# A change to a kernel

A Trainium2 kernel in Tile for eight cores. Each change is traced through the code before it is run; then its result is given, and at the end why.

## The inputs

From the reference program:

~~~python
D_MODEL = 1024
BATCH = 1
SEQ = 1024
DEPTH = 2
CHUNK = 64
Q_BLOCK = 128
N_MIXERS = 2
BRANCH_WIDTH = D_MODEL
IN_WIDTH = 4 * BRANCH_WIDTH
SB_HEADS = 16
SB_HEAD_DIM = BRANCH_WIDTH // SB_HEADS
DIFF_HEADS = 8
DIFF_HEAD_DIM = BRANCH_WIDTH // (2 * DIFF_HEADS)
N_DIFF_LAYERS = DEPTH // N_MIXERS
ALIBI_MAX_EXP = 8.0
RMS_EPS = 1e-6
NEG_INF = -1e30
kernel_name = "hybrid_stickbreak_diffattn_adaln_trunk"
_drawn_inputs = setup_float32
def setup_float32(seed: int = 0) -> dict:
    key = jax.random.key(0)
    ks = jax.random.split(key, 12)
    d = D_MODEL
    f = jnp.float32
    x = jax.random.normal(ks[0], (BATCH, SEQ, d), f)
    c = jax.random.normal(ks[1], (BATCH, d), f)
    w_ada = jax.random.normal(ks[2], (DEPTH, d, 3 * d), f) * (0.5 * d ** -0.5)
    b_ada = jax.random.normal(ks[3], (DEPTH, 3 * d), f) * 0.01
    g_pre = 1.0 + 0.1 * jax.random.normal(ks[4], (DEPTH, d), f)
    g_post = 1.0 + 0.1 * jax.random.normal(ks[5], (DEPTH, d), f)
    w_in = jax.random.normal(ks[6], (DEPTH, d, IN_WIDTH), f) * d ** -0.5
    w_out = jax.random.normal(ks[7], (DEPTH, BRANCH_WIDTH, d), f) * BRANCH_WIDTH ** -0.5
    diff_lambda = 0.1 * jax.random.normal(ks[8], (N_DIFF_LAYERS, 4, DIFF_HEAD_DIM), f)
    diff_subln = 1.0 + 0.1 * jax.random.normal(ks[9], (N_DIFF_LAYERS, 2 * DIFF_HEAD_DIM), f)
    return {"x": x, "c": c, "w_ada": w_ada, "b_ada": b_ada, "g_pre": g_pre, "g_post": g_post,
            "w_in": w_in, "w_out": w_out, "diff_lambda": diff_lambda, "diff_subln": diff_subln}
def setup_float32(seed=0):
    import zlib
    import numpy as np
    out = dict(_drawn_inputs(seed))
    spreads = {}
    factors = {'b_ada': 3.234}
    for name, (base, spread) in spreads.items():
        noise = np.random.default_rng([zlib.crc32(name.encode()), seed]).standard_normal(out[name].shape)
        drawn = base * np.exp(spread * noise) if base else spread * noise
        out[name] = __import__('jax').numpy.asarray(drawn.astype(out[name].dtype))
    for name, factor in factors.items():
        out[name] = (out[name] * factor).astype(out[name].dtype)
    return out
def setup_inputs():
    return {k: jnp.asarray(v).astype(jnp.bfloat16) for k, v in setup_float32(0).items()}
~~~

## The kernel

This version passes the check below.

~~~python
import math
import ml_dtypes
import numpy as np
import concourse.bass as bass
import concourse.tile as tile
from concourse import mybir
ALL = ("core_a", "core_b", "hbm")
AF = mybir.ActivationFunctionType
OP = mybir.AluOpType
BF = mybir.dt.bfloat16
FH = mybir.dt.float16
F32 = mybir.dt.float32
GROUPS = [list(range(8))]
EPS = 1e-6
PIECES = ((0, 2), (2, 1), (3, 1))
LAM_INIT = 0.8 - 0.6 * math.exp(-0.3)
def input_shard_spec():
    return {
        "w_ada": (None, None, ALL),
        "b_ada": (None, ALL),
    }
def _constants(nc):
    eye = np.eye(128, dtype=np.float32)
    r = np.arange(128)
    strict = np.where(r[:, None] >= r[None, :], -1e30, 0.0).astype(np.float32)
    cb = np.concatenate([eye, strict, np.ones((128, 128), np.float32)], axis=1).astype(ml_dtypes.bfloat16)
    later = np.where(r[:, None] >= r[None, :], -8.0, 0.0)
    ch = np.concatenate([later, np.full((128, 128), -8.0)], axis=1).astype(np.float16)
    pair = (r[:, None] % 32 == r[None, :] % 32).astype(np.float32)
    cf = np.concatenate([eye, pair], axis=1)
    m = np.arange(1024)
    dist = np.abs(m[None, :] - 896 - r[:, None]).astype(np.float64)
    hidden = (m[None, :] >= 960) & (r[:, None] < 64)
    tab = np.stack([np.where(hidden, -1e30, -8.0 * 2.0 ** -(h + 1) * dist) for h in range(8)])
    tab = tab.reshape(1024, 1024).astype(np.float32)
    return (
        nc.inline_tensor(cb, "const_bf"),
        nc.inline_tensor(ch, "const_fh"),
        nc.inline_tensor(cf, "const_f32"),
        nc.inline_tensor(tab, "const_alibi"),
    )
def weave(a, b, na=1, nb=1):
    a, b = iter(a), iter(b)
    live = [True, True]
    while any(live):
        for t, (g, n) in enumerate(((a, na), (b, nb))):
            for _ in range(n):
                if live[t]:
                    try:
                        next(g)
                    except StopIteration:
                        live[t] = False
        yield
def chain(*gens):
    for g in gens:
        yield from g
def run(g):
    for _ in g:
        pass
def idle(n):
    for _ in range(n):
        yield
def kernel(tc, ins, outs):
    nc = tc.nc
    eng = mybir.EngineType
    from contextlib import ExitStack
    with ExitStack() as es:
        pools = (
            es.enter_context(tc.tile_pool(name="one", bufs=1)),
            es.enter_context(tc.tile_pool(name="wk", bufs=2)),
            es.enter_context(tc.tile_pool(name="wk3", bufs=5)),
            es.enter_context(tc.tile_pool(name="big", bufs=2, space=bass.MemoryType.PSUM)),
            es.enter_context(tc.tile_pool(name="sm", bufs=4, space=bass.MemoryType.PSUM)),
        )
        with tc.manual_schedule(engines={eng.SP}):
            _body(tc, nc, ins, outs, *pools)
def _body(tc, nc, ins, outs, one, wk, wk3, big_p, sm_p):
    eng = mybir.EngineType
    manual = tc.manual_schedule(engines={eng.PE, eng.Activation})
    manual.__enter__()
    out = outs[0]
    x, c = ins["x"], ins["c"]
    w_in, w_out = ins["w_in"], ins["w_out"]
    cbf_d, cfh_d, cf32_d, alibi_d = _constants(nc)
    def big(dt=F32, shape=(128, 2, 512)):
        return big_p.tile(list(shape), dt, tag="big", name="big")
    def sm(shape, dt=F32):
        return sm_p.tile(list(shape), dt, tag="sm", name="sm")
    SYNC = mybir.DependencyInfo(mybir.DependencyClass.Sync, mybir.DependencyReason.DATA)
    def after(ins_, dep):
        tc.add_manual_dep(ins_.ins, dep.ins.name, SYNC, reason="keep bulk loads behind the exchange")
    ld = nc.sync.dma_start
    nc.scalar.preload_act_table_set("natural_log_exp_and_others")
    c_sb = one.tile([128, 8], BF, name="c_sb")
    nc.scalar.dma_start(out=c_sb[:], in_=c[:, :].rearrange("o (p k) -> p (o k)", k=8))
    bada = one.tile([1, 2, 384], BF, name="bada")
    nc.scalar.dma_start(out=bada[:], in_=ins["b_ada"][:, :].unsqueeze(0))
    wada = [one.tile([128, 8, 384], BF, tag="wada", name="wada0"), None]
    for k in range(0, 8, 4):
        nc.scalar.dma_start(
            out=wada[0][:, k : k + 4, :], in_=ins["w_ada"][0].rearrange("(p k) c -> p k c", k=8)[:, k : k + 4, :]
        )
    pid = nc.sync.partition_id()
    xo = one.tile([128, 1024], BF, name="xo")
    ld(
        out=xo[:],
        in_=x[0].rearrange("(q r f) c -> q r f c", q=4, r=8)[:, bass.ds(pid, 1), :, :].rearrange("q r f c -> (q r) f c"),
    )
    vec = one.tile([32, 128], BF, name="vec")
    ld(out=vec[0:16, :], in_=ins["g_pre"][:, :].rearrange("l (c p) -> (l c) p", p=128))
    ld(out=vec[16:32, :], in_=ins["g_post"][:, :].rearrange("l (c p) -> (l c) p", p=128))
    cbf = one.tile([128, 384], BF, name="cbf")
    ld(out=cbf[:], in_=cbf_d[:, :])
    ident_t = one.tile([128, 128], BF, name="ident")
    nc.gpsimd.memset(ident_t[:], 1.0)
    nc.gpsimd.affine_select(
        out=ident_t[:],
        in_=ident_t[:],
        pattern=[[-1, 128]],
        compare_op=OP.is_equal,
        fill=0.0,
        base=0,
        channel_multiplier=1,
    )
    win = [one.tile([128, 8, 4, 128], BF, name=f"win{l}") for l in range(2)]
    def load_win(l, m):
        return ld(
            out=win[l][:, :, m, :],
            in_=w_in[l, :, bass.ds(pid * 128 + m * 1024, 128)].rearrange("(k p) c -> p k c", p=128),
        )
    win_k = load_win(0, 1)
    wout = [one.tile([128, 8, 1024], BF, name="wout0"), None]
    cfh = one.tile([128, 256], FH, name="cfh")
    cf32 = one.tile([128, 256], F32, name="cf32")
    alibi = one.tile([128, 1024], F32, name="alibi")
    lamv = one.tile([128, 4, 64], BF, name="lamv")
    gsub_c = one.tile([128, 1], BF, name="gsub_c")
    def load_wout1():
        wout[1] = one.tile([128, 8, 1024], BF, tag="hw", name="wout1")
        ld(out=wout[1][:], in_=w_out[1].rearrange("(k p) c -> p k c", p=128))
    ident, strict, ones = ident_t[:], cbf[:, 128:256], cbf[:, 256:384]
    later8, ones8 = cfh[:, 0:128], cfh[:, 128:256]
    ident_f, pair_f = cf32[:, 0:128], cf32[:, 128:256]
    eps = one.tile([128, 1], F32, name="eps")
    nc.gpsimd.memset(eps[:], EPS)
    one_bf = one.tile([1, 1], BF, name="one_bf")
    nc.gpsimd.memset(one_bf[:], 1.0)
    def sigmoid_to(dst, src, tmp):
        nc.scalar.activation(out=tmp, in_=src, func=AF.Exp, scale=-1.0)
        nc.vector.tensor_scalar(tmp, tmp, 1.0, 1e30, OP.add, OP.min)
        nc.vector.reciprocal(dst, tmp)
    ce = one.tile([128, 8], F32, name="ce")
    sigmoid_to(ce[:], c_sb[:], ce[:])
    cond = one.tile([128, 8], BF, name="cond")
    after(win_k, nc.vector.tensor_tensor(cond[:], ce[:], c_sb[:], OP.mult))
    gv = one.tile([128, 32], F32, name="gv")
    svec, shvec, gate = [None, None], [None, None], [None, None]
    def ada(l):
        acc = [sm([128, 1])[:] for _ in range(3)]
        for k in range(8):
            for t in range(3):
                nc.tensor.matmul(
                    acc[t], wada[l][:, k, t * 128 : (t + 1) * 128], cond[:, k : k + 1], start=k == 0, stop=False
                )
            if k == 3:
                yield
        for t in range(3):
            nc.tensor.matmul(acc[t], bada[0:1, l, t * 128 : (t + 1) * 128], one_bf[:], start=False, stop=True)
        mine = one.tile([128, 3], F32, name=f"adamine{l}")
        for t in range(3):
            ada.evac = nc.vector.tensor_copy(mine[:, t : t + 1], acc[t])
        ac = one.tile([128, 8, 3], F32, name=f"adac{l}")
        with tc.collective(replica_groups=GROUPS, shared_outs=[ac[:]], sems=1) as cc:
            inc = cc.remote_dma_broadcast_einops(ac[:], mine[:], remote_sem=cc.sems[0], repeat="R p t -> S p R t")
            cc.wait_inc(cc.sems[0], inc, acquire=[ac[:]])
        ada_all[l] = ac[:].rearrange("p r t -> p (r t)")
        yield
        if l:
            scale_vec(l)
    ada_all = [None, None]
    def scale_vec(l):
        flat = ada_all[l]
        s = one.tile([128, 8], F32, name=f"s{l}")
        nc.vector.scalar_tensor_tensor(s[:], flat[:, 8:16], 1.0, gv[:, l * 8 : l * 8 + 8], OP.add, OP.mult)
        svec[l], shvec[l] = s, flat[:, 0:8]
        g = one.tile([128, 8], F32, name=f"gg{l}")
        nc.vector.tensor_tensor(g[:], flat[:, 16:24], gv[:, 16 + l * 8 : 24 + l * 8], OP.mult)
        gate[l] = g
    def rstd_to(dst, src, scale, e=None):
        nc.scalar.activation(out=dst, in_=src, func=AF.Ln, scale=scale, bias=(e or eps)[:])
        nc.scalar.activation(out=dst, in_=dst, func=AF.Exp, scale=-0.5)
    def per_ch(v):
        return v.unsqueeze(2).broadcast_to([128, 8, 64])
    h0 = one.tile([128, 2, 8, 2, 8, 32], BF, name="h0T", tag="hw")
    hT = [[h0[:, h] for h in range(2)], [None] * 3]
    def send_rows(cc, sem, dst, src):
        inc = 0
        for q in range(dst.shape[2]):
            inc += cc.remote_dma_broadcast_einops(
                dst[:, :, q, :, :], src[:, :, q * 32 : q * 32 + 32], remote_sem=sem, repeat="R p c f -> S p c R f"
            )
        return inc
    def gather_rows(dst, src):
        with tc.collective(replica_groups=GROUPS, shared_outs=[dst], sems=1) as cc:
            inc = send_rows(cc, cc.sems[0], dst, src)
            cc.wait_inc(cc.sems[0], inc, acquire=[dst])
    xoT = one.tile([128, 8, 128], F32, name="xoT")
    junk0 = wk.tile([128, 1024], BF, tag="th", name="junk")
    ss0 = one.tile([128, 1], F32, name="ss0")
    rs0 = one.tile([128, 1], F32, name="rs0")
    nc.scalar.activation(out=junk0[:], in_=xo[:], func=AF.Square, accum_out=ss0[:])
    rstd_to(rs0[:], ss0[:], 1.0 / 1024)
    xn = one.tile([128, 1024], BF, name="xn")
    nc.vector.tensor_scalar(xn[:], xo[:], rs0[:], None, OP.mult)
    g = ada(0)
    next(g)
    next(g)
    pt = sm([128, 8, 128], BF)
    for k in range(8):
        nc.tensor.transpose(pt[:, k, :], xn[:, k * 128 : (k + 1) * 128], ident)
    pgv = sm([128, 32], BF)
    nc.tensor.transpose(pgv[:], vec[:], ident[0:32, 0:32])
    nc.vector.tensor_copy(gv[:], pgv[:])
    scale_vec(0)
    ptr = sm([128, 8, 128], BF)
    for k in range(8):
        nc.tensor.transpose(ptr[:, k, :], xo[:, k * 128 : (k + 1) * 128], ident)
    after(load_win(0, 0), ada.evac)
    hs0 = [one.tile([128, 8, 64], BF, name=f"hs0{h}") for h in range(2)]
    tm = wk.tile([128, 8, 64], F32, name="t")
    nc.vector.tensor_tensor(tm[:], pt[:, :, 0:64], per_ch(svec[0][:]), OP.mult)
    mod = nc.vector.tensor_tensor(hs0[0][:], tm[:], per_ch(shvec[0]), OP.add)
    for k in range(8):
        nc.scalar.activation(
            out=hs0[1][:, k, :],
            in_=pt[:, k, 64:128],
            func=AF.Identity,
            scale=svec[0][:, k : k + 1],
            bias=shvec[0][:, k : k + 1],
        )
    with tc.collective(replica_groups=GROUPS, shared_outs=hT[0], sems=2) as cc:
        incs = [send_rows(cc, cc.sems[h], hT[0][h], hs0[h][:]) for h in range(2)]
        for h in range(2):
            cc.wait_inc(cc.sems[h], incs[h], acquire=[hT[0][h]])
    after(load_win(0, 3), mod)
    load_win(0, 2)
    ld(out=cfh[:], in_=cfh_d[:, :])
    with tc.issue_after(mod.ins):
        nc.vector.tensor_copy(xoT[:], ptr[:])
    run(g)
    qT = [one.tile([128, 1024], BF, name=f"qT{l}") for l in range(2)]
    kT = [one.tile([128, 1024], BF, name=f"kT{l}") for l in range(2)]
    vv = [one.tile([128, 8, 128], BF, name=f"vv{l}") for l in range(2)]
    gz0 = [one.tile([128, 512], F32, name=f"gz0{h}") for h in range(2)]
    zboth = one.tile([128, 2, 512], F32, name="zc", tag="z")
    zc = [zboth[:, h] for h in range(2)]
    def bulk_loads():
        wada[1] = one.tile([128, 8, 384], BF, tag="wada", name="wada1")
        src1 = ins["w_ada"][1].rearrange("(p k) c -> p k c", k=8)
        after(ld(out=wada[1][:], in_=src1), inproj_qk.first)
        ld(out=wout[0][:], in_=w_out[0].rearrange("(k p) c -> p k c", p=128))
        for m in range(4):
            load_win(1, m)
        ld(out=cf32[:], in_=cf32_d[:, :])
        ld(out=alibi[:], in_=alibi_d[bass.ds(pid * 128, 128), :])
        ld(out=lamv[:], in_=ins["diff_lambda"][0].partition_broadcast(128))
        ld(out=gsub_c[:], in_=ins["diff_subln"][0].unsqueeze(1))
    def inproj_qk(l, h):
        r0, n = (PIECES[h][0] * 256, PIECES[h][1] * 256) if l else (h * 512, 512)
        cols = slice(r0, r0 + n)
        for m in (1, 0):
            ps = sm([128, n])
            for k in range(8):
                mm = nc.tensor.matmul(ps[:], win[l][:, k, m, :], hT[l][h][:, k, :, :, :], start=k == 0, stop=k == 7)
                inproj_qk.first = inproj_qk.first or mm
                if k % 2 == 1:
                    yield
            if m == 1:
                nc.scalar.copy(kT[l][:, cols], ps[:])
            else:
                nc.vector.tensor_copy(qT[l][:, cols], ps[:])
    inproj_qk.first = None
    def inproj0_vz(h):
        ps = sm([128, 512])
        for k in range(8):
            nc.tensor.matmul(ps[:], win[0][:, k, 3, :], hT[0][h][:, k, :, :, :], start=k == 0, stop=k == 7)
            if k % 2 == 1:
                yield
        nc.scalar.activation(out=gz0[h][:], in_=ps[:], func=AF.Softplus, scale=-1.0)
        nc.vector.tensor_copy(zc[h], ps[:])
        ps = sm([128, 4, 128])
        for i in range(4):
            for k in range(8):
                nc.tensor.matmul(
                    ps[:, i, :], hT[0][h][:, k, i // 2, 4 * (i % 2) : 4 * (i % 2) + 4, :], win[0][:, k, 2, :], start=k == 0, stop=k == 7
                )
            yield
        nc.vector.tensor_copy(vv[0][:, 4 * h : 4 * h + 4, :], ps[:])
    def gates0(h):
        nc.scalar.activation(out=gz0[h][:], in_=gz0[h][:], func=AF.Exp, scale=-1.0)
        nc.gpsimd.tensor_tensor(gz0[h][:], gz0[h][:], zc[h], OP.mult)
    class Stick:
        def __init__(self, h):
            self.h, self.q0, self.nj = h, 512 * h, 4 * (h + 1)
            self.off = [max(0, 128 * j - self.q0) for j in range(self.nj)] + [512]
            sp = one.tile([128, self.nj, 2, 512], FH, name=f"sp{h}", tag="spb" if h else "hf10")
            st = [one.tile([128, 2, 512], FH, name=f"st{h}{j}") for j in range(2)]
            if h:
                sh = one.tile([128, 4, 2, 512], FH, name="st1", tag="hf11")
                st += [sh[:, j] for j in range(4)]
            self.sp, self.st = [sp[:, j] for j in range(self.nj)], st
            self.after = [None] * self.nj
        def logits(self, ps, j, stop):
            off, q0 = self.off, self.q0
            diag = 128 * j >= q0
            for hd in range(2):
                pr = slice(hd * 64, hd * 64 + 64)
                nc.tensor.matmul(
                    ps[:, hd, off[j] : 512],
                    kT[0][pr, j * 128 : (j + 1) * 128],
                    qT[0][pr, q0 + off[j] : q0 + 512],
                    start=True,
                    stop=stop and not diag,
                )
            if diag:
                for hd in range(2):
                    nc.tensor.matmul(ps[:, hd, off[j] : off[j] + 128], ident, strict, start=False, stop=stop)
        def spread(self):
            off, sp, st, after, nj = self.off, self.sp, self.st, self.after, self.nj
            for j in reversed(range(nj)):
                ps = big()
                self.logits(ps, j, True)
                nc.scalar.activation(
                    out=sp[j][:, :, off[j] :], in_=ps[:, :, off[j] :], func=AF.Softplus, scale=0.125
                )
                if j == nj - 2:
                    after[j] = sp[j + 1]
                elif j < nj - 2:
                    a, b = off[j + 1], off[j + 2]
                    if b > a:
                        nc.vector.tensor_copy(st[j][:, :, a:b], sp[j + 1][:, :, a:b])
                    nc.vector.tensor_tensor(st[j][:, :, b:], sp[j + 1][:, :, b:], after[j + 1][:, :, b:], OP.add)
                    after[j] = st[j]
                yield
        def attend(self, pc, ahead=1):
            qa, nq = PIECES[pc]
            lo, n = qa * 256 - self.q0, nq * 256
            hi, per = lo + n, 512 // n
            off = [max(o, lo) for o in self.off]
            nj = sum(o < hi for o in off)
            pv = sm([128, n])
            def weights(js):
                ps = big(shape=(128, 2, per, n))
                for i, j in enumerate(js):
                    for hd in range(2):
                        pr = slice(hd * 64, hd * 64 + 64)
                        nc.tensor.matmul(
                            ps[:, hd, i, off[j] - lo :],
                            kT[0][pr, j * 128 : (j + 1) * 128],
                            qT[0][pr, self.q0 + off[j] : self.q0 + hi],
                            start=i == 0,
                            stop=False,
                        )
                w = wk3.tile([128, 2, per, n], BF, tag="e", name="w")
                end = [len(js) - 1, js[-1] == nj - 1]
                for i, j in enumerate(js):
                    a, last = off[j] - lo, j == nj - 1
                    for hd in range(2):
                        if 128 * j >= self.q0 + lo:
                            nc.tensor.matmul(ps[:, hd, i, a : a + 128], ident, strict, start=False, stop=False)
                    for hd in range(2):
                        nc.tensor.matmul(
                            ps[:, hd, i, a:], later8, self.sp[j][:, hd, off[j] : hi], start=False, stop=last
                        )
                    if not last:
                        for hd in range(2):
                            nc.tensor.matmul(
                                ps[:, hd, i, off[j + 1] - lo :],
                                ones8,
                                self.after[j][:, hd, off[j + 1] : hi],
                                start=False,
                                stop=end == [i, last],
                            )
                groups = [js] if all(off[j] == lo for j in js) else [[j] for j in js]
                for gr in groups:
                    i0, i1, a = gr[0] - js[0], gr[-1] - js[0] + 1, off[gr[0]] - lo
                    nc.scalar.activation(
                        out=w[:, :, i0:i1, a:], in_=ps[:, :, i0:i1, a:], func=AF.Exp, scale=0.125
                    )
                return w
            def values(js, w):
                for i, j in enumerate(js):
                    a = off[j] - lo
                    for hd in range(2):
                        nc.tensor.matmul(
                            pv[hd * 64 : hd * 64 + 64, a:],
                            vv[0][:, j, hd * 64 : hd * 64 + 64],
                            w[:, hd, i, a:],
                            start=j == 0,
                            stop=j == nj - 1,
                        )
            todo = []
            for j0 in range(0, nj, per):
                js = list(range(j0, min(j0 + per, nj)))
                todo.append((js, weights(js)))
                if len(todo) > ahead:
                    values(*todo.pop(0))
                yield
            while todo:
                values(*todo.pop(0))
                yield
            y = one.tile([128, n], BF, name=f"y0{pc}")
            nc.vector.tensor_tensor(y[:], pv[:], gz0[self.h][:, lo:hi], OP.mult)
            y0[pc] = y
    y0 = [None] * 3
    def exchange(y, name):
        n = y.shape[-1] // 256
        yr = one.tile([128, 8, n * 32], BF, name=name)
        with tc.collective(replica_groups=GROUPS, shared_outs=[yr[:]], sems=1, stream="a2a") as cc:
            inc = 0
            for q in range(n):
                inc += cc.remote_dma_broadcast_einops(
                    yr[:, :, q * 32 : q * 32 + 32],
                    y[:, q * 256 : q * 256 + 256],
                    remote_sem=cc.sems[0],
                    rearrange="R p (S f) -> S p R f",
                )
            cc.wait_inc(cc.sems[0], inc, acquire=[yr[:]])
        return yr
    x1 = [one.tile([128, 8, 32 * n], F32, name=f"x1{pc}") for pc, (_, n) in enumerate(PIECES)]
    def outproj0(pc, yr):
        qa, nq = PIECES[pc]
        w = nq * 32
        def per_c(v):
            return v.unsqueeze(2).broadcast_to([128, 8, w])
        ps = sm([128, 8, w])[:]
        for n in range(8):
            for k in range(8):
                nc.tensor.matmul(
                    ps[:, n, :], wout[0][:, k, n * 128 : (n + 1) * 128], yr[:, k, :], start=k == 0, stop=k == 7
                )
            if n % 4 == 3:
                yield
        rs = wk.tile([128, 64], F32, name="rs64")
        rs_b = rs[:, 0:w].unsqueeze(1).broadcast_to([128, 8, w])
        def square(src):
            sq = wk.tile([128, 8, 64], BF, name="sq")
            nc.scalar.activation(out=sq[:, :, 0:w], in_=src, func=AF.Square)
            return sq
        def total(sq):
            dst = sm([128, w])
            for k in range(8):
                nc.tensor.matmul(dst[:], ones, sq[:, k, 0:w], start=k == 0, stop=k == 7)
            rstd_to(rs[:, 0:w], dst[:], 1.0 / 1024)
        sq = square(ps)
        t = wk.tile([128, 8, 64], F32, name="t")
        gy = t[:, :, 0:w]
        nc.vector.tensor_tensor(gy, ps, per_c(gate[0][:]), OP.mult)
        yield
        total(sq)
        nc.vector.tensor_tensor(gy, gy, rs_b, OP.mult)
        nc.vector.tensor_tensor(x1[pc][:], gy, xoT[:, :, qa * 32 : qa * 32 + w], OP.add)
        sq = square(x1[pc][:])
        t = wk.tile([128, 8, 64], F32, name="t")
        xs = t[:, :, 0:w]
        nc.vector.tensor_tensor(xs, x1[pc][:], per_c(svec[1][:]), OP.mult)
        yield
        total(sq)
        nc.vector.tensor_tensor(xs, xs, rs_b, OP.mult)
        hs = wk.tile([128, 8, 64], BF, name="hs")
        nc.vector.tensor_tensor(hs[:, :, 0:w], xs, per_c(shvec[1]), OP.add)
        hT[1][pc] = one.tile([128, 8, nq, 8, 32], BF, name=f"h1T{pc}", **({"tag": "hf10"} if pc == 0 else {}))
        gather_rows(hT[1][pc][:], hs[:, :, 0:w])
    gsub = one.tile([128, 1], F32, name="gsub")
    neglam = one.tile([128, 1], F32, name="neglam")
    def lam_setup():
        nc.vector.tensor_scalar(gsub[:], gsub_c[:], 1.0 - LAM_INIT, None, OP.mult)
        d = one.tile([128, 2], F32, name="lamd")
        pr = one.tile([128, 2, 64], F32, name="lampr")
        for i in range(2):
            nc.vector.tensor_tensor_reduce(
                pr[:, i, :], lamv[:, 2 * i, :], lamv[:, 2 * i + 1, :], 1.0, 0.0, OP.mult, OP.add, d[:, i : i + 1]
            )
        e = one.tile([128, 2], F32, name="lame")
        nc.scalar.activation(out=e[:], in_=d[:], func=AF.Exp)
        nc.vector.scalar_tensor_tensor(neglam[:], e[:, 1:2], -LAM_INIT, e[:, 0:1], OP.add, OP.subtract)
    def inproj1_vz(pc):
        qa, nq = PIECES[pc]
        for q in range(nq):
            ps = sm([128, 2, 2, 128])
            for ii in range(2):
                for k in range(8):
                    nc.tensor.matmul(
                        ps[:, ii, :, :],
                        hT[1][pc][:, k, q, 4 * ii : 4 * ii + 4, :],
                        win[1][:, k, 2:4, :],
                        start=k == 0,
                        stop=k == 7,
                    )
                yield
            t0 = 2 * (qa + q)
            nc.vector.tensor_copy(vv[1][:, t0 : t0 + 2, :], ps[:, :, 0, :])
            nc.scalar.copy(gz1[:, t0 : t0 + 2, :], ps[:, :, 1, :])
    def gates1(pc):
        qa, nq = PIECES[pc]
        z = gz1[:, 2 * qa : 2 * (qa + nq), :]
        thb = wk.tile([128, 4, 128], F32, tag="th", name="th")
        th = thb[:, 0 : 2 * nq, :]
        nc.vector.tensor_scalar(th, z, -80.0, None, OP.max)
        nc.scalar.activation(out=th, in_=th, func=AF.Exp, scale=-1.0)
        nc.scalar.activation(out=th, in_=th, func=AF.Ln, bias=1.0)
        nc.scalar.activation(out=th, in_=th, func=AF.Exp, scale=-1.0)
        nc.vector.tensor_tensor(z, th, z, OP.mult)
    y1 = [one.tile([128, 256], BF, name=f"y1{t}") for t in range(4)]
    class Diff:
        def __init__(self, i):
            self.i, self.W = i, 128 * (i + 1)
        def probs(self):
            i, W = self.i, self.W
            if W <= 512:
                b = big()
                lp = [b[:, 0, :], b[:, 1, :]]
            else:
                lp = [big(shape=(128, 1024))[:] for _ in range(2)]
            for a in range(0, W, 512):
                for n in range(2):
                    pr = slice(n * 64, n * 64 + 64)
                    nc.tensor.matmul(
                        lp[n][:, a : min(a + 512, W)],
                        qT[1][pr, i * 128 : (i + 1) * 128],
                        kT[1][pr, a : min(a + 512, W)],
                        start=True,
                        stop=True,
                    )
            self.es = []
            sums = []
            for n in range(2):
                lg = wk.tile([128, 1024], F32, tag="lg", name="lg")
                mx = wk3.tile([128, 1], F32, tag="mx", name="mx")
                nc.vector.tensor_tensor_reduce(
                    lg[:, 0:W], lp[n][:, 0:W], alibi[:, 1024 - W :], -0.125, 3.0e38, OP.add, OP.min, mx[:]
                )
                e = wk3.tile([128, 1024], BF, tag="e", name="e")
                sm_ = wk3.tile([128, 1], F32, tag="sumx", name="sumx")
                nc.scalar.activation(
                    out=e[:, 0:W], in_=lg[:, 0:W], func=AF.Exp, scale=-1.0, bias=mx[:], accum_out=sm_[:]
                )
                self.es.append(e)
                sums.append(sm_)
            sl = wk3.tile([128, 1], F32, tag="sl", name="sl")
            nc.vector.tensor_tensor(sl[:], sums[0][:], neglam[:], OP.mult)
            self.eb = wk3.tile([128, 1], F32, tag="eb", name="eb")
            nc.vector.scalar_tensor_tensor(self.eb[:], sums[0][:], EPS, sums[0][:], OP.mult, OP.mult)
            rc = wk3.tile([128, 1], F32, tag="rc", name="rc")
            nc.vector.reciprocal(rc[:], sums[1][:])
            d = wk3.tile([128, 128], BF, tag="d", name="d")
            nc.vector.tensor_scalar(d[:], ident, rc[:], sl[:], OP.mult, OP.mult)
            self.ds = [ident, d[:]]
        def combine(self):
            i = self.i
            self.wt = wk3.tile([128, 8, 128], BF, tag="e", name="wt")
            for a in range(0, i + 1, 4):
                b = min(a + 4, i + 1)
                wp = sm([128, 4, 128])
                for k in range(a, b):
                    for n in range(2):
                        nc.tensor.matmul(
                            wp[:, k - a, :],
                            self.es[n][:, k * 128 : (k + 1) * 128],
                            self.ds[n],
                            start=n == 0,
                            stop=n == 1,
                        )
                if a:
                    nc.vector.tensor_copy(self.wt[:, a:b, :], wp[:, 0 : b - a, :])
                else:
                    nc.scalar.copy(self.wt[:, a:b, :], wp[:, 0 : b - a, :])
        def values(self):
            i = self.i
            po = sm([128, 128])
            for k in range(i + 1):
                nc.tensor.matmul(po[:], self.wt[:, k, :], vv[1][:, k, :], start=k == 0, stop=k == i)
            junk = wk.tile([128, 128], BF, name="junk1")
            rs = wk.tile([128, 1], F32, name="rs1")
            nc.scalar.activation(out=junk[:], in_=po[:], func=AF.Square, accum_out=rs[:])
            rstd_to(rs[:], rs[:], 1.0 / 128, self.eb)
            self.yy = wk.tile([128, 128], BF, name="yy")
            nc.vector.scalar_tensor_tensor(self.yy[:], po[:], rs[:], gz1[:, i, :], OP.mult, OP.mult)
        def turn(self):
            i = self.i
            pt = sm([128, 128], BF)
            nc.tensor.transpose(pt[:], self.yy[:], ident)
            nc.vector.tensor_scalar(
                y1[i // 2][:, (i % 2) * 128 : (i % 2 + 1) * 128], pt[:], gsub[:], None, OP.mult
            )
    def diff(tiles):
        n = len(tiles)
        ds = [Diff(i) for i in tiles]
        for s in range(n + 3):
            if s < n:
                ds[s].probs()
                yield
            if 0 <= s - 3 < n:
                ds[s - 3].turn()
            if 0 <= s - 2 < n:
                ds[s - 2].values()
                yield
            if 0 <= s - 1 < n:
                ds[s - 1].combine()
                yield
    ggrow = one.tile([128, 256], F32, name="ggrow")
    x1r = [one.tile([128, 256], BF, name=f"x1r{t}") for t in range(4)]
    def final_prep():
        gb = one.tile([128, 8, 32], BF, name="gb")
        nc.vector.tensor_copy(gb[:], gate[1][:].unsqueeze(2).broadcast_to([128, 8, 32]))
        pg = sm([128, 256])
        for n in range(8):
            p0 = (n // 2) * 32
            nc.tensor.matmul(
                pg[p0 : p0 + 32, (n % 2) * 128 : (n % 2 + 1) * 128],
                gb[:, n, :],
                ident,
                start=True,
                stop=True,
                tile_position=(0, p0),
            )
        nc.vector.tensor_copy(ggrow[:], pg[:])
    def rows_back(pc):
        qa, nq = PIECES[pc]
        xb = wk.tile([128, 8, 64], BF, name="xb")
        nc.vector.tensor_copy(xb[:, :, 0 : nq * 32], x1[pc][:])
        for q in range(nq):
            pt = sm([128, 256], BF)
            for n in range(8):
                p0 = (n // 2) * 32
                nc.tensor.transpose(
                    pt[p0 : p0 + 32, (n % 2) * 128 : (n % 2 + 1) * 128],
                    xb[:, n, q * 32 : q * 32 + 32],
                    ident,
                    tile_position=(0, p0),
                )
            nc.vector.tensor_copy(x1r[qa + q][:], pt[:])
    def outproj1(t, yr):
        ps = sm([128, 256])[:]
        for k in range(8):
            for cg in range(4):
                nc.tensor.matmul(
                    ps[cg * 32 : cg * 32 + 32, :],
                    yr[:, k, :],
                    wout[1][:, k, cg * 256 : (cg + 1) * 256],
                    start=k == 0,
                    stop=k == 7,
                    tile_position=(0, cg * 32),
                )
        yield
        junk = wk.tile([128, 256], BF, name="junk2")
        ss = wk.tile([128, 1], F32, name="ss2")
        nc.scalar.activation(out=junk[:], in_=ps, func=AF.Square, accum_out=ss[:])
        tt = wk.tile([128, 256], F32, tag="t", name="t2")
        nc.vector.tensor_tensor(tt[:], ps, ggrow[:], OP.mult)
        yield
        pss = sm([128, 1])
        nc.tensor.matmul(pss[:], pair_f, ss[:], start=True, stop=True)
        rs = wk.tile([128, 1], F32, name="rs2")
        rstd_to(rs[:], pss[:], 1.0 / 1024)
        yield
        fin = wk.tile([128, 256], BF, name="fin")
        nc.vector.scalar_tensor_tensor(fin[:], tt[:], rs[:], x1r[t][:], OP.mult, OP.add)
        fa = one.tile([128, 8, 256], BF, name=f"fa{t}", tag=f"fa{t % 2}")
        with tc.collective(replica_groups=GROUPS, shared_outs=[fa[:]], sems=1, stream="out") as cc:
            inc = cc.remote_dma_broadcast_einops(
                fa[:], fin[:], remote_sem=cc.sems[0], repeat="R p f -> S p R f"
            )
            cc.wait_inc(cc.sems[0], inc, acquire=[fa[:]])
        for cg in range(4):
            nc.sync.dma_start(
                out=out[0, t * 256 : (t + 1) * 256, cg * 256 : (cg + 1) * 256].rearrange("(R r) c -> r R c", r=32),
                in_=fa[cg * 32 : cg * 32 + 32, :, :],
            )
    A, B = Stick(0), Stick(1)
    run(inproj_qk(0, 0))
    bulk_loads()
    run(inproj0_vz(0))
    run(weave(A.spread(), inproj_qk(0, 1), 1, 2))
    run(weave(chain(idle(2), B.spread()), inproj0_vz(1)))
    load_wout1()
    nc.scalar.preload_act_table_set("natural_log_exp_and_others")
    gates0(0)
    run(weave(A.attend(0), ada(1)))
    yr = [None] * 3
    yr[0] = exchange(y0[0], "yr00")
    gates0(1)
    gz1 = one.tile([128, 8, 128], F32, name="gz1", tag="z")
    final_prep()
    def step(*gs, n=1):
        for _ in range(n):
            for g in gs:
                next(g, None)
    o0 = outproj0(0, yr[0])
    at = B.attend(1)
    step(at)
    step(o0, n=3)
    step(at)
    step(o0)
    run(at)
    yr[1] = exchange(y0[1], "yr01")
    run(o0)
    at = B.attend(2)
    step(at, n=2)
    o1 = outproj0(1, yr[1])
    step(o1, n=3)
    step(at)
    step(o1)
    run(at)
    yr[2] = exchange(y0[2], "yr02")
    run(o1)
    lam_setup()
    gq = inproj_qk(1, 0)
    step(gq, n=4)
    o2 = outproj0(2, yr[2])
    step(o2, n=3)
    run(gq)
    step(o2)
    D = [Diff(i) for i in range(8)]
    D[0].probs()
    gv_ = inproj1_vz(0)
    step(gv_)
    run(o2)
    D[1].probs()
    run(gv_)
    gates1(0)
    D[0].combine()
    D[2].probs()
    run(inproj_qk(1, 1))
    D[0].values()
    D[1].combine()
    D[3].probs()
    run(inproj1_vz(1))
    D[0].turn()
    D[1].values()
    D[2].combine()
    run(inproj_qk(1, 2))
    D[7].probs()
    D[1].turn()
    y1r = [None] * 4
    y1r[0] = exchange(y1[0], "yr10")
    D[2].values()
    D[3].combine()
    run(inproj1_vz(2))
    D[6].probs()
    D[2].turn()
    D[3].values()
    gates1(2)
    D[7].combine()
    rows_back(0)
    D[3].turn()
    y1r[1] = exchange(y1[1], "yr11")
    D[5].probs()
    D[7].values()
    D[6].combine()
    gates1(1)
    f = outproj1(0, y1r[0])
    step(f, n=2)
    D[7].turn()
    D[4].probs()
    D[6].values()
    run(f)
    rows_back(1)
    D[5].combine()
    D[6].turn()
    y1r[3] = exchange(y1[3], "yr13")
    f = outproj1(1, y1r[1])
    step(f, n=2)
    D[5].values()
    D[4].combine()
    run(f)
    rows_back(2)
    D[5].turn()
    D[4].values()
    f = outproj1(3, y1r[3])
    step(f, n=2)
    D[4].turn()
    y1r[2] = exchange(y1[2], "yr12")
    run(f)
    run(outproj1(2, y1r[2]))
    manual.__exit__(None, None, None)
~~~

## The check

Each version is built for the chip and then run in the instruction-level simulator with its race detector on. The run must end, and the outputs must be finite and agree with the reference within bounds. A version can fail by a data race, a semaphore race, a deadlock, NaN or inf, wrong values, a read of memory that it has not written, or a refusal by the build. The simulator fills memory that was never written with NaN and refuses most reads of bytes that still belong to an earlier tile. Tile gives a tile its slot at its first write; tiles of one tag take their slots in the order in which the code first writes them, while other ready work may be reordered; a deadlock over slots is found when the kernel is built.

## Change 1, to the kernel above

~~~diff
--- before.py
+++ after.py
@@ -501,16 +501,15 @@
             t0 = 2 * (qa + q)
             nc.vector.tensor_copy(vv[1][:, t0 : t0 + 2, :], ps[:, :, 0, :])
             nc.scalar.copy(gz1[:, t0 : t0 + 2, :], ps[:, :, 1, :])
-    def gates1(pc):
-        qa, nq = PIECES[pc]
-        z = gz1[:, 2 * qa : 2 * (qa + nq), :]
-        thb = wk.tile([128, 4, 128], F32, tag="th", name="th")
-        th = thb[:, 0 : 2 * nq, :]
-        nc.vector.tensor_scalar(th, z, -80.0, None, OP.max)
+    def gates1(q, eng):
+        z = gz1[:, 2 * q : 2 * q + 2, :]
+        thb = wk.tile([128, 2, 128], F32, tag="th", name="th")
+        th = thb[:]
+        eng.tensor_scalar(th, z, -80.0, None, OP.max)
         nc.scalar.activation(out=th, in_=th, func=AF.Exp, scale=-1.0)
         nc.scalar.activation(out=th, in_=th, func=AF.Ln, bias=1.0)
         nc.scalar.activation(out=th, in_=th, func=AF.Exp, scale=-1.0)
-        nc.vector.tensor_tensor(z, th, z, OP.mult)
+        eng.tensor_tensor(z, th, z, OP.mult)
     y1 = [one.tile([128, 256], BF, name=f"y1{t}") for t in range(4)]
     class Diff:
         def __init__(self, i):
@@ -710,77 +709,79 @@
     o1 = outproj0(1, yr[1])
     step(o1, n=3)
     step(at)
+    gq = inproj_qk(1, 0)
+    step(gq, n=4)
     step(o1)
+    run(gq)
+    D = [Diff(i) for i in range(8)]
+    lam_setup()
+    D[0].probs()
+    step(at)
     run(at)
     yr[2] = exchange(y0[2], "yr02")
     run(o1)
-    lam_setup()
-    gq = inproj_qk(1, 0)
-    step(gq, n=4)
+    D[1].probs()
+    gv_ = inproj1_vz(0)
+    step(gv_, n=3)
     o2 = outproj0(2, yr[2])
     step(o2, n=3)
-    run(gq)
+    D[0].combine()
+    gates1(0, nc.gpsimd)
+    D[2].probs()
+    run(gv_)
     step(o2)
-    D = [Diff(i) for i in range(8)]
-    D[0].probs()
-    gv_ = inproj1_vz(0)
-    step(gv_)
-    run(o2)
-    D[1].probs()
-    run(gv_)
-    gates1(0)
-    D[0].combine()
-    D[2].probs()
-    run(inproj_qk(1, 1))
-    D[0].values()
     D[1].combine()
     D[3].probs()
+    gq = inproj_qk(1, 1)
+    step(gq, n=4)
+    run(o2)
+    gates1(1, nc.gpsimd)
+    run(gq)
+    D[0].values()
+    D[2].combine()
+    D[5].probs()
     run(inproj1_vz(1))
+    gates1(2, nc.gpsimd)
     D[0].turn()
     D[1].values()
-    D[2].combine()
+    D[3].combine()
     run(inproj_qk(1, 2))
     D[7].probs()
     D[1].turn()
     y1r = [None] * 4
     y1r[0] = exchange(y1[0], "yr10")
     D[2].values()
-    D[3].combine()
+    D[5].combine()
     run(inproj1_vz(2))
-    D[6].probs()
     D[2].turn()
     D[3].values()
-    gates1(2)
+    D[6].probs()
+    gates1(3, nc.vector)
     D[7].combine()
     rows_back(0)
     D[3].turn()
     y1r[1] = exchange(y1[1], "yr11")
-    D[5].probs()
+    D[5].values()
+    D[4].probs()
     D[7].values()
     D[6].combine()
-    gates1(1)
     f = outproj1(0, y1r[0])
     step(f, n=2)
+    D[5].turn()
     D[7].turn()
-    D[4].probs()
+    run(f)
     D[6].values()
-    run(f)
+    D[4].combine()
     rows_back(1)
-    D[5].combine()
+    f = outproj1(1, y1r[1])
+    step(f, n=2)
     D[6].turn()
     y1r[3] = exchange(y1[3], "yr13")
-    f = outproj1(1, y1r[1])
-    step(f, n=2)
-    D[5].values()
-    D[4].combine()
     run(f)
     rows_back(2)
-    D[5].turn()
     D[4].values()
-    f = outproj1(3, y1r[3])
-    step(f, n=2)
     D[4].turn()
     y1r[2] = exchange(y1[2], "yr12")
-    run(f)
+    run(outproj1(3, y1r[3]))
     run(outproj1(2, y1r[2]))
     manual.__exit__(None, None, None)
~~~

### Trace

1. Hunks in order.
 - `gates1(q, eng)`: per 256-row block, `th` becomes [128,2,128] F32 (tag "th", wk, 2 slots); max and mult run on `eng`.
 - `inproj_qk(1, 0)`, `lam_setup`, `D[0].probs()` move into `B.attend(2)` (tags "e", "sm", "big").
 - `o2`, `D[1]`, `gv_`, `D[0].combine`, `gates1(0)` and `D[2].probs` are reordered; `D[0].values` moves behind `D[3].probs`.
 - `D[5].probs` goes before `D[7]`, and `D[6]`, `D[4]` shift.
 - The tail reorders `values`, `turn`, `outproj1` (tags "yy", "eb", "e", "fa").

2. `gates1` operands. `th` is 2*128*4 = 1024 bytes against `junk0` at 2048 in the same tag, so the slot does not grow. Pool gets `tensor_scalar` with max and `tensor_tensor` on `gz1` and `th`, both SBUF F32. The Trainium skill's PSUM page bars GpSimd from PSUM; no operand is there. Exp, Ln(1+), Exp stay on ScalarE, and the clamp at -80 is unchanged.

3. Is each gate block written before it is read?
 - `inproj1_vz(0)` yields twice per q. `step(gv_, n=3)` passes the q=0 copies (`gz1[:, 0:2]`) and stops inside q=1. `gates1(0)` needs only 0:2.
 - `run(gv_)` writes 2:4 before `gates1(1)`; `inproj1_vz(1)` writes 4:6 before `gates1(2)`; `inproj1_vz(2)` writes 6:8 before `gates1(3)`.
 - Readers: D0 and D1 use block 0, D2 and D3 block 1, D5 and D4 block 2, D7 and D6 block 3. Every `values` is traced after its gate. Tile orders Pool's in-place mult before DVE's read by access history.

4. Projection coverage. D0 to D3 read kT[1] columns below 512, from `inproj_qk(1, 0)`, run before `D[0].probs`. D5 reads keys 0:768 and queries 640:768; `run(gq)` of piece 1 precedes it. D7, D6 and D4 follow `inproj_qk(1, 2)`. `D[5].values` reads vv[1] tiles 0..5, complete after `inproj1_vz(1)`. `lam_setup` precedes the first `neglam` use; `lamv` and `alibi` were loaded in `bulk_loads`. `hT[1][0]` comes from `run(o0)`, before `B.attend(2)`.

5. Tag "e", five slots, holding `w`, two `e` per probs, and `wt`. `B.attend(2)` has nj=8, per=2, four groups. At its third step one `w` is pending. D0.probs makes 3, the next step transiently 4, and `run(at)` leaves 2. D1.probs makes 4. D0.combine adds wt0 for 5, then D0's pair goes: 3. D2.probs: 5. D1.combine needs wt1: for i=1 all matmuls reading the pair precede the ScalarE copy that first writes wt1, so the pair frees first. Live after: wt0, wt1, D2's pair = 4.

6. D3.probs wants two more: its second `e` is a sixth tile. Can it ever get a slot? wt0 is freed by `D[0].values`, traced later, and ScalarE is in manual order, so ScalarE stalls at that Exp. Must PE wait for ScalarE before reaching D0's matmul? PE has between them: `gq` m=1, the second `total` of o2, `gq` m=0. Their inputs are ready: `sq` was squared in `step(o2)`, before D3, and hT[1][1] comes from o1.
 The sm slots are the tight part. m=1 `ps` waits for the stalled `nc.scalar.copy`, `dst` waits for the stalled Ln, m=0 `ps` is emptied by VectorE, and `po` is fourth. Earlier sm tiles (wp1, o2's ps, the vz ps) have consumers ahead of the stalled Exp. Exactly four fit, so `po` runs, wt0 frees and the Exp proceeds.

7. The same pattern at D5.probs. Live before: wt1, wt2, D3's pair = 4; the second `e` needs wt1, freed by `D[1].values`. PE crosses `inproj1_vz(1)` (its ps held by a stalled ScalarE copy), D0.turn's pt, then po: three sm tiles. D0.turn needs `yy`, whose ScalarE work and gate precede D5. No loop closes. `gates1(2)` on Pool waits for that stalled copy, but PE needs nothing from it before D1.values.

8. At D7.probs: wt2, wt3, D5's pair = 4, the second `e` waits for `D[2].values`. Between lie D1.turn and the y1[0] exchange; PE needs only D1's `yy`, computed earlier. `inproj_qk(1, 2)` is evacuated before D7. It resolves.

9. D5.combine, i=5: wt3, D5's pair, D7's pair = 5, wt5 is sixth. Its first write, the a=0 copy, precedes in code the a=4 matmuls still reading D5's pair. Those sit on PE, need a second wp in sm (four slots) and do not depend on the copy. PE finishes, the pair frees, the copy goes. D7.combine (wt5, D7's pair, D6's pair) is alike. After it wt5, wt7, D6's pair; D5.values drops to 3, D4.probs 5, D7.values 4, D6.combine fits.

10. Other tags. `eb` lives from probs to values: at most four (0,1,2,3; 1,2,3,5; 2,3,5,7) in five slots. `d` is shorter lived. `yy` has two slots: D5 and D7 are both live before `D[5].turn`, and D6.values follows both turns. "lg" has two slots, released by successive Exps; the first Exp of a stalled pair is not the one waiting. `big` is emptied by VectorE.

11. Exchange order. y1[0] leaves after turns 0 and 1, y1[1] after 2 and 3, y1[3] after 7 and 6, y1[2] after 5 and 4. Collective order remains yr10, yr11, out 0, yr13, out 1, yr12, out 3, out 2. `rows_back(0)`, (1), (2) each precede the `outproj1` reading their x1r. `fa` keeps order 0,1,3,2 over two tags.

12. Cross-engine loop through Pool? o2's gather needs `hs`, whose ScalarE rstd comes before the Exp of `gates1(1)`; o2's exchange precedes `gates1(0)` only with data from earlier attend work. No wait points back. How Tile places collective waits on queues is not printed.

13. Weighing. The riskiest new access is the second `e` of D3.probs, a sixth tile in a five-slot tag with exactly four sm tiles needed by PE; `po = sm([128, 128])` in `D[0].values` takes the last one and frees wt0. Values and write-before-read orders hold. The forecast is a pass, with a slot deadlock at build as the main remaining risk.

Verdict before the run: it passes the check (chance of passing: 70 in 100).

### Result

The version passed the check.

## Why change 1 passed

A near version read memory that it had not written, or went out of bounds:

~~~text
concourse.bass_interp.WorkerFailure: Worker process crashed during simulation: 1 (exit code 1), 2 (exit code 1), 3 (exit code 1), 4 (exit code 1), 5 (exit code 1), 6 (exit code 1), 7 (exit code 1), 8 (exit code 1)
Worker 1 raised RuntimeError: Attempt to read data for sbuf tensor neglam_267 (id: 52) accessed memory that's uninitialized
(The other workers' errors are in this exception's `raised`, and on stderr.)
~~~

From that version to this one:

~~~diff
--- before.py
+++ after.py
@@ -715,7 +715,7 @@
     run(gq)
     D = [Diff(i) for i in range(8)]
+    lam_setup()
     D[0].probs()
     step(at)
-    lam_setup()
     run(at)
     yr[2] = exchange(y0[2], "yr02")
~~~

The easiest place to break it was the moved `D[0].probs()`. Its line `nc.vector.tensor_tensor(sl[:], sums[0][:], neglam[:], OP.mult)` reads `neglam`, whose only writer is the last line of `lam_setup`. Here `lam_setup()` stands directly before `D[0].probs()`, so the write is traced first and Tile makes the read wait for it; `lamv` was loaded in `bulk_loads`.

The near version has the call two lines lower, after `step(at)`. The read is then traced before any write, and the later write can only wait for the read. Its message names the tensor `neglam_267` as "uninitialized", which fits exactly that one differing line. The deciding rule, from the code and the message: a dependency on data exists only if its writer is traced before the reader.

The other close place is tag "e" with five slots. At `D[3].probs()` the second `e` needs the slot of D0's `wt`, which `D[0].values()` frees. PE reaches those matmuls with m=1 `ps`, the second `dst`, m=0 `ps` and `po`, four "sm" tiles in four slots. The pass shows that this builds; no run here shows that line failing.

On a chip. No chip run of this version is shown, and a pass in the simulator leaves that open.

The trace in hindsight. The forecast was right. Step 4 closed the risk that the near run exposes, in one clause: "`lam_setup` precedes the first `neglam` use". Step 13 ranked the sixth "e" tile as riskier; recounted, its counts in steps 5 to 9 hold.

Step 10 is false where it says "`big` is emptied by VectorE": that holds for `lp` in `Diff`, but the `ps` of `weights` in `B.attend(2)`, now interleaved with `D[0].probs()`, is read by the ScalarE Exp. Those Exps precede D0's or follow it without needing a later one, so no loop results.

The pass settles the slot-deadlock doubt for tags "e" and "sm". Step 12 left collective waits open; `cc.wait_inc` holds no engine by default.

To carry over. When a consumer such as `D[0].probs()` is moved earlier in a Tile kernel, check that each small one-off tile it reads (`neglam`) still has its writer traced before it. Then count the live slots of the shared tags at the new position.
